# A change to a kernel

A Trainium2 kernel in Tile for eight cores. Each change is traced through the code before it is run; then its result is given, and at the end why.

## The inputs

From the reference program:

~~~python
D_MODEL = 4096
BATCH = 1
SEQ = 256
DEPTH = 2
HEAD_DIM = 128
GRID_W = 64
Q_BLOCK = 128
NORM_EPS = 1e-6
NEG_INF = -1e30
A_HEADS = 16
A_KV_HEADS = 4
ROPE_THETA = 10000.0
B_HEADS = 16
NA_ROWS_MAX = 8
NA_COLS = 16
C_HEADS = 32
C_KV_HEADS = 8
C_WINDOW = 128
A_Q = A_HEADS * HEAD_DIM
A_KV = A_KV_HEADS * HEAD_DIM
B_W = B_HEADS * HEAD_DIM
AB_WIDTH = A_Q + B_W
AB_IN = A_Q + 2 * A_KV + 3 * B_W + AB_WIDTH
C_Q = C_HEADS * HEAD_DIM
C_KV = C_KV_HEADS * HEAD_DIM
C_IN = C_Q + 2 * C_KV + C_Q
N_EVEN = (DEPTH + 1) // 2
N_ODD = DEPTH // 2
kernel_name = "hybrid_gqa_natten_swa_gated_encoder"
_drawn_inputs = setup_float32
def setup_float32(seed: int = 0) -> dict:
    key = jax.random.key(0)
    ks = jax.random.split(key, 12)
    f32 = jnp.float32
    x = jax.random.normal(ks[0], (BATCH, SEQ, D_MODEL), f32)
    norm_w = 1.0 + 0.02 * jax.random.normal(ks[1], (DEPTH, D_MODEL), f32)
    w_in_ab = jax.random.normal(ks[2], (N_EVEN, D_MODEL, AB_IN), f32) * D_MODEL ** -0.5
    w_out_ab = jax.random.normal(ks[3], (N_EVEN, AB_WIDTH, D_MODEL), f32) * AB_WIDTH ** -0.5
    q_norm_a = 1.0 + 0.02 * jax.random.normal(ks[4], (N_EVEN, HEAD_DIM), f32)
    k_norm_a = 1.0 + 0.02 * jax.random.normal(ks[5], (N_EVEN, HEAD_DIM), f32)
    rpb_b = 0.1 * jax.random.normal(ks[6], (N_EVEN, B_HEADS, 2 * NA_ROWS_MAX - 1, 2 * NA_COLS - 1), f32)
    w_in_c = jax.random.normal(ks[7], (N_ODD, D_MODEL, C_IN), f32) * D_MODEL ** -0.5
    w_out_c = jax.random.normal(ks[8], (N_ODD, C_Q, D_MODEL), f32) * C_Q ** -0.5
    sink_c = 0.5 * jax.random.normal(ks[9], (N_ODD, C_HEADS), f32)
    final_norm_w = 1.0 + 0.02 * jax.random.normal(ks[10], (D_MODEL,), f32)
    return {"x": x, "norm_w": norm_w, "w_in_ab": w_in_ab, "w_out_ab": w_out_ab,
            "q_norm_a": q_norm_a, "k_norm_a": k_norm_a, "rpb_b": rpb_b,
            "w_in_c": w_in_c, "w_out_c": w_out_c, "sink_c": sink_c,
            "final_norm_w": final_norm_w}
def setup_float32(seed=0):
    import zlib
    import numpy as np
    out = dict(_drawn_inputs(seed))
    spreads = {}
    factors = {'norm_w': 8.0,
     'q_norm_a': 8.0,
     'k_norm_a': 8.0,
     'rpb_b': 7.11,
     'sink_c': 5.417,
     'final_norm_w': 2.852}
    for name, (base, spread) in spreads.items():
        noise = np.random.default_rng([zlib.crc32(name.encode()), seed]).standard_normal(out[name].shape)
        drawn = base * np.exp(spread * noise) if base else spread * noise
        out[name] = __import__('jax').numpy.asarray(drawn.astype(out[name].dtype))
    for name, factor in factors.items():
        out[name] = (out[name] * factor).astype(out[name].dtype)
    return out
def setup_inputs():
    return {k: jnp.asarray(v).astype(jnp.bfloat16) for k, v in setup_float32(0).items()}
~~~

## The kernel

This version passes the check below. Parts that the changes do not touch are left out, as marked.

~~~python
import math
import numpy as np
import ml_dtypes
from concourse import mybir, bass
F32 = mybir.dt.float32
BF = mybir.dt.bfloat16
I32 = mybir.dt.int32
F16 = mybir.dt.float16
FR = mybir.dt.float32r
S16 = 1.0 / 16
ACT = mybir.ActivationFunctionType
OP = mybir.AluOpType
AX = mybir.AxisListType
D = 4096
# ... lines 15 to 27 left out
def _tables():
# ... lines 29 to 35 left out
    ident = np.eye(128, dtype=np.float32)
# ... lines 37 to 43 left out
    kc = np.arange(64)
    nmask = np.where((kc[None, :] >= cs[:, None]) & (kc[None, :] < cs[:, None] + 16), 0.0, NEG).astype(np.float32)
    negd = np.zeros((128, 2, 256), np.float32)
# ... lines 47 to 52 left out
def kernel(tc, ins, outs):
# ... lines 54 to 59 left out
    pid = nc.partition_id()
# ... lines 61 to 63 left out
    w_c = ins["w_in_c"][0]
    wo_ab = ins["w_out_ab"][0]
    wo_c = ins["w_out_c"][0]
    out = outs[0]
    with tc.sbuf_pool(name="cst", bufs=1) as cst, tc.sbuf_pool(name="wp", bufs=7) as wp, \
# ... lines 69 to 72 left out
        ident = ident_t[:]
# ... lines 74 to 76 left out
        rev, negd = cb[:, 0:128], cb[:, 128:640]
        nwr2 = cst.tile([6, 128], BF, name="nwr2")
        cf = cst.tile([128, 192], F32, name="cf")
        nmask = cf[:, 128:192]
        ident_ft = cst.tile([128, 128], F32, name="ident_ft")
        ident_f = ident_ft[:]
        ones_bf = cst.tile([128, 128], BF, name="ones_bf")
        nc.vector.memset(ones_bf[:], 1.0)
        ident_h = cst.tile([128, 128], F16, name="ident_h")
        nc.vector.tensor_copy(ident_h[:], ident)
        nc.gpsimd.tensor_copy(ident_f, ident)
        ones_h = cst.tile([128, 1], F16, name="ones_h")
# ... lines 89 to 95 left out
        def pst(shape, dt, tag, nm):
            return ps.tile(shape, dt, name=nm, tag=tag)
        def rsqrt_small(dst, ssum, n, scl):
            v = wk.tile([128, n], F32, name="nr_v", tag="nr_v%d" % n)
            nc.vector.tensor_scalar(out=v[:], in0=ssum, scalar1=scl, scalar2=EPS, op0=OP.mult, op1=OP.add)
            ib = wk.tile([128, n], I32, name="nr_i", tag="nr_i%d" % n)
            nc.vector.tensor_scalar(out=ib[:], in0=v[:].bitcast(I32), scalar1=1, scalar2=None, op0=OP.logical_shift_right)
            y = wk.tile([128, n], F32, name="nr_y", tag="nr_y%d" % n)
            nc.vector.tensor_scalar(out=y[:].bitcast(I32), in0=ib[:], scalar1=-1.0, scalar2=float(0x5F3759DF), op0=OP.mult, op1=OP.add)
            t = wk.tile([128, n], F32, name="nr_t", tag="nr_t%d" % n)
            for it in range(3):
                nc.vector.tensor_tensor(out=t[:], in0=y[:], in1=y[:], op=OP.mult)
                nc.vector.scalar_tensor_tensor(out=t[:], in0=t[:], scalar=-0.5, in1=v[:], op0=OP.mult, op1=OP.mult)
                nc.vector.scalar_tensor_tensor(out=(dst if it == 2 else y[:]), in0=t[:], scalar=1.5, in1=y[:], op0=OP.add, op1=OP.mult)
        def bcast_cols(col, dst, nm):
            pb = pst([128, 256], F32, "att", "pb_" + nm)
            for tb in range(2):
                dg = wk.tile([128, 128], F32, name="dg", tag="th")
                nc.vector.tensor_scalar(out=dg[:], in0=ident_f, scalar1=col[:, tb:tb + 1], scalar2=None, op0=OP.mult)
                nc.tensor.matmul(pb[:, tb * 128:(tb + 1) * 128], lhsT=ones_f[:], rhs=dg[:], start=True, stop=True)
# ... lines 116 to 122 stand in the diff
                hs_.append(t)
                for k in range(0, 16, step):
# ... lines 125 to 146 stand in the diff
                def gather(dst, src, sem, cc=cc):
                    inc = cc.remote_dma_broadcast_einops(dst, src, remote_sem=sem, repeat=AG)
                    cc.wait_inc(sem, inc, acquire=[dst])
# ... lines 150 to 159 stand in the diff
                        nc.sync.dma_start(out=hv[nm, c // 4][:, c % 4 * 4:c % 4 * 4 + 4, :],
                                          in_=w_ab[c * 512:(c + 1) * 512, bass.ds(pid * 256 + oB + 2048 * i, 256)].rearrange("(t p) f -> p t f", p=128))
                wvb = lambda k, c0, n=128: hv["vb", k // 16][:, k % 16, c0:c0 + n]
                wqb = lambda: None
                wkb = lambda: None
                wqb.chunk = lambda c: hv["qb", c // 4][:, c % 4 * 4:c % 4 * 4 + 4, :]
                wkb.chunk = lambda c: hv["kb", c // 4][:, c % 4 * 4:c % 4 * 4 + 4, :]
                wrq, wrk = [], []
                nc.sync.dma_start(out=cf[:], in_=c_f32[:, :])
                nc.sync.dma_start(out=cb[:], in_=c_bf[:, 128:768])
                nc.sync.dma_start(out=nwr2[0:4, :], in_=ins["norm_w"][1, bass.ds(pid * 512, 512)].rearrange("(t p) -> t p", p=128))
                nc.sync.dma_start(out=nwr2[4:5, :], in_=ins["q_norm_a"][:, :])
                nc.sync.dma_start(out=nwr2[5:6, :], in_=ins["k_norm_a"][:, :])
                rp = cst.tile([128, 2, 2, 256], BF, name="rp", tag="S2a")
                rtab = ins["rpb_b"][0]
                def load_rp(r):
                    for h in range(2):
                        src = bass.AP(tensor=rtab.tensor, offset=rtab.offset + h * 465 + (7 - r) * 31 + 15 - 63,
                                      ap=[[1, 64], [31, 4], [1, 64]])
                        nc.sync.dma_start(
                            out=rp[(r % 2) * 64:(r % 2) * 64 + 64, h, r // 2, :].rearrange("p (a b) -> p a b", a=4), in_=src)
                wkv_t = big.tile([128, 32, 128], BF, name="wkv", tag="K")
                for k in range(0, 32, 8):
                    nc.sync.dma_start(out=wkv_t[:, k:k + 8, :], in_=w_ab[k * 128:(k + 8) * 128, bass.ds(pid * 128 + 2048, 128)].rearrange("(t p) f -> p t f", p=128))
                    load_rp(k // 8)
                wkv = lambda k, c0, n=128: wkv_t[:, k, c0:c0 + n]
                wqa = wblock("qa", w_ab, bass.ds(pid * 256, 256))
                oG = 2048 + 1024 + 6144
                xs = cst.tile([128, 2, 512], BF, name="xs", tag="S2b")
                nc.sync.dma_start(out=xs[:], in_=x[:, bass.ds(pid * 512, 512)].rearrange("(b p) f -> p b f", p=128))
                slp = cst.tile([128, 4], F32, name="slp")
                nc.sync.dma_start(out=slp[:], in_=c_sl[bass.ds(pid, 1), :, :].rearrange("a p f -> (a p) f"))
                snk_b = cst.tile([128, 4], BF, name="snk_b")
                nc.sync.dma_start(out=snk_b[:], in_=ins["sink_c"][0:1, :].to_broadcast([128, 4]))
                fwb = cst.tile([128, 512], BF, name="fwb")
                nc.sync.dma_start(out=fwb[:], in_=ins["final_norm_w"][None, :].to_broadcast([128, 512]))
                wgB = wblock("gB", w_ab, bass.ds(pid * 256 + oG + 2048, 256))
                wgA = wblock("gA", w_ab, bass.ds(pid * 256 + oG, 256))
                wo1 = {}
# ... lines 199 to 241 stand in the diff
                            eng.tensor_copy(t_[:, i:i + 2, :], wsrc.chunk(c)[:, i:i + 2, :])
                        dst.append(t_)
# ... lines 244 to 263 stand in the diff
                rsqrt_small(rs1[:], tot[:], 2, 1.0 / D)
                rb1 = cst.tile([128, 256], F32, name="rb1")
                bcast_cols(rs1, rb1[:], "x")
                rb1g = cst.tile([128, 256], F32, name="rb1g")
                nc.vector.tensor_scalar(out=rb1g[:], in0=rb1[:], scalar1=16.0, scalar2=None, op0=OP.mult)
                rs1g = cst.tile([128, 2], F32, name="rs1g")
                nc.vector.tensor_scalar(out=rs1g[:], in0=rs1[:], scalar1=16.0, scalar2=None, op0=OP.mult)
                rb1x2 = rb1[:].unsqueeze(1).to_broadcast([128, 2, 256])
                btab = cst.tile([128, 2, 2, 256], F32, name="btab", tag="S4")
                for h in range(2):
                    pbt = pst([128, 2, 256], F32, "att", "pbt")
                    for qb in range(2):
                        nc.tensor.matmul(pbt[:, qb, :], lhsT=rev, rhs=rp[:, h, qb, :], start=True, stop=True)
                    for qb in range(2):
                        nc.vector.scalar_tensor_tensor(out=btab[:, h, qb, :].rearrange("p (a b) -> p a b", a=4), in0=pbt[:, qb, :].rearrange("p (a b) -> p a b", a=4), scalar=1.0 / SCALE, in1=nmask.unsqueeze(1).to_broadcast([128, 4, 64]), op0=OP.mult, op1=OP.add)
                qbT = cst.tile([128, 2, 256], F32, name="qbT", tag="S1a")
                kbT = cst.tile([128, 2, 256], F32, name="kbT", tag="S1b")
                vb = cst.tile([128, 2, 256], F16, name="vb")
                nc.vector.tensor_tensor(out=qbT[:], in0=acc_q[:], in1=rb1x2, op=OP.mult)
                nc.vector.tensor_tensor(out=kbT[:], in0=acc_k[:], in1=rb1x2, op=OP.mult)
                for tb in range(2):
                    nc.scalar.activation(out=vb[:, tb, :], in_=acc_v[:, tb, :], func=ACT.Copy, scale=rs1g[:, tb:tb + 1])
                def unit(w, c0, rhs_of, ks, nm, accs=None, start=True, stop=True):
                    a = accs if accs is not None else pst([128, 256], F32, "acc", nm)
                    for i, k in enumerate(ks):
                        nc.tensor.matmul(a[:], lhsT=w(k, c0), rhs=rhs_of(k),
                                         start=start and i == 0, stop=stop and i == len(ks) - 1)
                    return a
                xk = lambda k: xT[:, k, :]
                def scores(qT, kT, nm):
                    s = pst([128, 2, 256], F32, "att", "s_" + nm)
                    for qb in range(2):
                        nc.tensor.matmul(s[:, qb, :], lhsT=qT[:, qb * 128:(qb + 1) * 128], rhs=kT, start=True, stop=True)
                    return s
                def softmax_tab(s, tab, sink=None):
                    sp = wk.tile([128, 2, 256], F32, name="sp", tag="sp")
                    m = wk.tile([128, 2], F32, name="m", tag="m")
                    for qb in range(2):
                        nc.vector.tensor_tensor_reduce(out=sp[:, qb, :], in0=s[:, qb, :], in1=tab[:, qb, :], scale=SCALE,
# ... lines 303 to 305 left out
                    nc.vector.tensor_scalar(out=nb[:], in0=m[:], scalar1=-1.0, scalar2=None, op0=OP.mult)
                    return exp_norm(sp, nb, None, sink)
                def exp_norm(sp, nb, sc, sink=None):
                    p = wk.tile([128, 2, 256], F16, name="p", tag="p")
                    sm = wk.tile([128, 2], F32, name="sm", tag="sm")
                    for qb in range(2):
                        nc.scalar.activation(out=p[:, qb, :], in_=sp[:, qb, :], func=ACT.Exp, bias=nb[:, qb:qb + 1],
                                             scale=(1.0 if sc is None else sc[:, qb:qb + 1]), accum_out=sm[:, qb:qb + 1])
                    if sink is not None:
                        es = wk.tile([128, 2], F32, name="es", tag="es")
                        nc.scalar.activation(out=es[:], in_=nb[:], func=ACT.Exp, bias=sink, scale=1.0)
                        nc.vector.tensor_tensor(out=sm[:], in0=sm[:], in1=es[:], op=OP.add)
                    ri = wk.tile([128, 2], F32, name="ri", tag="ri")
                    nc.vector.reciprocal(ri[:], sm[:])
                    for qb in range(2):
                        nc.vector.tensor_scalar(out=p[:, qb, :], in0=p[:, qb, :], scalar1=ri[:, qb:qb + 1], scalar2=None, op0=OP.mult)
                    return p
                def pvt_(p, nm):
                    pt = pst([128, 2, 256], F16, "att", "pt_" + nm)
# ... lines 325 to 327 left out
                    pts = wk.tile([128, 2, 256], F16, name="pts", tag="pts")
                    nc.vector.tensor_copy(pts[:], pt[:])
                    return pts
                def pvo(pts, vsl, nm):
                    o = pst([128, 256], F32, "att", "o_" + nm)
                    for kb in range(2):
                        nc.tensor.matmul(o[:], lhsT=vsl(kb), rhs=pts[:, kb, :], start=kb == 0, stop=kb == 1)
                    os_ = wk.tile([128, 256], F32, name="os", tag="os", bufs=3)
                    nc.scalar.copy(os_[:], o[:])
                    return os_
                def gated(a, rb, o, ydst):
                    g = wk.tile([128, 256], F32, name="g", tag="g")
                    nc.vector.tensor_tensor(out=g[:], in0=a[:], in1=rb, op=OP.mult)
                    th = wk.tile([128, 256], F32, name="th", tag="th")
# ... lines 342 to 359 stand in the diff
                sB = [scores(qbT[:, h, :], kbT[:, h, :], "B%d" % h) for h in range(2)]
                pB = [softmax_tab(sB[h], btab[:, h]) for h in range(2)]
                ptB, oBt = {}, {}
                def after_q(i):
                    if i == 5:
                        ptB[0] = pvt_(pB[0], "B0")
                    elif i == 6:
                        ptB[1] = pvt_(pB[1], "B1")
# ... lines 368 to 385 stand in the diff
                vpid = nc.vector.partition_id()
                nc.vector.tensor_copy(kz[:], ev_kv[:, bass.ds(vpid // 2, 1), :].rearrange("p a f -> p (a f)"))
                nc.vector.tensor_copy(vz[:], ev_kv[:, bass.ds(vpid // 2 + 4, 1), :].rearrange("p a f -> p (a f)"))
                for b in range(4):
                    nc.gpsimd.tensor_copy(ks_[b * 32:b * 32 + 32, :], kz[(b ^ 1) * 32:(b ^ 1) * 32 + 32, :])
                sqq = cst.tile([128, 3, 256], F16, name="sqq")
                nc.scalar.activation(out=sqq[:, 2, :], in_=kz[:], func=ACT.Square, scale=S16)
                qz = cst.tile([128, 2, 256], F32, name="qz")
                qs_ = cst.tile([128, 2, 256], F32, name="qs_", tag="S1a")
                for h in range(2):
                    nc.vector.tensor_tensor(out=qz[:, h, :], in0=a_q[h][:], in1=rb1[:], op=OP.mult)
                nc.scalar.activation(out=sqq[:, 0:2, :], in_=qz[:], func=ACT.Square, scale=S16)
                for b in range(4):
                    eng = nc.gpsimd.tensor_copy if b % 2 else nc.scalar.copy
                    eng(qs_[b * 32:b * 32 + 32, :, :], qz[(b ^ 1) * 32:(b ^ 1) * 32 + 32, :, :])
                a_g = {}
                def unit_h(w, c0, nm, mids):
                    a = pst([128, 256], F32, "acc", nm)
                    for q in range(4):
                        for f in mids.get(q, ()):
                            f()
                        unit(w, c0, xk, range(q * 8, q * 8 + 8), nm, accs=a, start=q == 0, stop=q == 3)
# ... lines 408 to 411 left out
                va = cst.tile([128, 2, 128], F16, name="va")
                qr = cst.tile([128, 2, 256], F32, name="qr")
                kr = cst.tile([128, 256], F32, name="kr")
                def v_tok():
                    pvt = pst([128, 2, 128], F16, "att", "pvt")
                    for tb in range(2):
                        nc.tensor.transpose(pvt[:, tb, :], vz[:, tb * 128:(tb + 1) * 128], ident_h[:])
                    nc.scalar.copy(va[:], pvt[:])
                def head_ms():
                    pss = pst([128, 3, 2], F32, "att", "pss")
                    for i in range(3):
                        for tb in range(2):
# ... lines 424 to 426 left out
                def rope():
# ... lines 428 to 431 left out
                    nc.vector.tensor_tensor(out=t4[:], in0=ks_[:], in1=sw[:, 1, :], op=OP.mult)
                    nc.vector.tensor_tensor(out=t3[:], in0=t3[:], in1=t4[:], op=OP.add)
                    nc.vector.tensor_tensor(out=kr[:], in0=t3[:], in1=rkb[:], op=OP.mult)
                    t1 = wk.tile([128, 2, 256], F32, name="t1", tag="sp")
                    t2 = wk.tile([128, 2, 256], F32, name="t2", tag="sp")
                    nc.vector.tensor_tensor(out=t1[:], in0=qz[:], in1=cw[:, 0:1, :].to_broadcast([128, 2, 256]), op=OP.mult)
                    nc.vector.tensor_tensor(out=t2[:], in0=qs_[:], in1=sw[:, 0:1, :].to_broadcast([128, 2, 256]), op=OP.mult)
                    nc.vector.tensor_tensor(out=qr[:], in0=t1[:], in1=t2[:], op=OP.add)
                a_g["B0"] = unit_h(wgB, 0, "a_gB0", {1: [v_tok], 2: [head_ms]})
            y1 = big.tile([128, 2, 8, 512], F16, name="y1", tag="B")
            yB, yA = y1[:, 0], y1[:, 1]
            with tc.collective(replica_groups=GROUP, shared_outs=[y1[:]], sems=2) as cc:
                s_yB, s_yA = cc.sems
                ysB = cst.tile([128, 2, 256], F16, name="ysB")
# ... lines 446 to 448 left out
                gather(yB, ysB[:].rearrange("p a f -> p (a f)"), s_yB, cc)
                sA = [scores(qr[:, h, :], kr[:], "A%d" % h) for h in range(2)]
                pA = []
                for h in range(2):
                    m = wk.tile([128, 2], F32, name="m", tag="m")
                    nc.vector.tensor_reduce(out=m[:], in_=sA[h][:], axis=AX.X, op=OP.max)
                    nb = wk.tile([128, 2], F32, name="nb", tag="nb")
                    nc.vector.scalar_tensor_tensor(out=nb[:], in0=m[:], scalar=-1.0, in1=scq[:, h * 2:h * 2 + 2], op0=OP.mult, op1=OP.mult)
                    pA.append(exp_norm(sA[h], nb, scq[:, h * 2:h * 2 + 2]))
                x0T = cst.tile([128, 4, 256], BF, name="x0T")
                def resid():
                    px0 = pst([128, 4, 256], BF, "att", "px0")
                    for u in range(4):
                        for tb in range(2):
                            nc.tensor.transpose(px0[:, u, tb * 128:(tb + 1) * 128], xs[:, tb, u * 128:(u + 1) * 128], ident)
                    nc.scalar.copy(x0T[:], px0[:])
                ptA, oAt = {}, {}
                vA = lambda kb: va[:, kb, :]
                def ptA_(h):
                    ptA[h] = pvt_(pA[h], "A%d" % h)
                def oA_(h):
# ... lines 470 to 476 stand in the diff
            hg = big.tile([128, 4, 8, 256], F16, name="hg", tag="A")
            ssg = big.tile([128, 8, 2], F32, name="ssg")
            with tc.collective(replica_groups=GROUP, shared_outs=[hg[:], ssg[:]], sems=5) as cc:
                s_h0, s_h1, s_h2, s_h3, s_ss = cc.sems
                yk = lambda k: y1[:, 1 - k // 16, k % 16 // 2, (k % 2) * 256:(k % 2) * 256 + 256]
                a_o = [unit(wo1f, u * 128, yk, range(16, 32), "a_o%d" % u, stop=False) for u in range(4)]
                x1T = cst.tile([128, 4, 256], F32, name="x1T", tag="S4")
                hs = cst.tile([128, 4, 256], F16, name="hs", tag="S2a")
                sq1 = cst.tile([128, 4, 256], BF, name="sq1", tag="S2b")
                pss2 = None
                for u in range(4):
                    unit(wo1f, u * 128, yk, range(16), "x", accs=a_o[u], start=False)
                    nc.vector.scalar_tensor_tensor(out=x1T[:, u, :], in0=a_o[u][:], scalar=16.0, in1=x0T[:, u, :], op0=OP.mult, op1=OP.add)
                    nc.vector.tensor_scalar(out=hs[:, u, :], in0=x1T[:, u, :], scalar1=nwc[:, 32 + u:33 + u], scalar2=S16, op0=OP.mult, op1=OP.mult)
                    nc.scalar.activation(out=sq1[:, u, :], in_=x1T[:, u, :], func=ACT.Square)
                    if u == 0:
                        gather(hg[:, 0], hs[:, 0, :], s_h0, cc)
                    elif u == 1:
                        gather(hg[:, 1], hs[:, 1, :], s_h1, cc)
                    elif u == 3:
                        gather(hg[:, 2], hs[:, 2, :], s_h2, cc)
                        gather(hg[:, 3], hs[:, 3, :], s_h3, cc)
                def hk(r, u):
                    return hg[:, u, r, :]
                b_kv = pst([128, 2, 256], F32, "acc", "b_kv")
                b_q = [pst([128, 2, 256], F32, "acc", "b_q%d" % i) for i in range(2)]
                def kvpart(r, u, first, last):
                    k = 4 * r + u
                    nc.tensor.matmul(b_kv[:, 0, :], lhsT=wkc(k, 0), rhs=hk(r, u), start=first, stop=last, skip_group_check=True)
                    for tb in range(2):
                        nc.tensor.matmul(b_kv[:, 1, tb * 128:(tb + 1) * 128], lhsT=hk(r, u)[:, tb * 128:(tb + 1) * 128], rhs=wkc(k, 128),
                                         start=False, stop=last, skip_group_check=True)
                def qpart(r, u, i, first, last):
                    k = 4 * r + u
# ... lines 511 to 550 stand in the diff
                nc.vector.tensor_tensor(out=kc[:], in0=b_kv[:, 0, :], in1=rb2[:], op=OP.mult)
# ... lines 552 to 559 stand in the diff
                s_y = cc.sems
# ... lines 561 to 567 stand in the diff
                def pt_(h, p):
                    return lambda: ptC.__setitem__(h, pvt_(p, "C%d" % h))
                def o_(h):
                    return lambda: oC.__setitem__(h, pvo(ptC[h], vs, "C%d" % h))
                def gates(i, mids):
                    a = pst([128, 256], F32, "acc", "b_g%d" % i)
                    for q in range(4):
                        for f in mids.get(q, ()):
# ... lines 576 to 586 stand in the diff
                gated(g0, rb2[:], oC[0], ys2[:, 0, :])
                gated(g1, rb2[:], oC[1], ys2[:, 1, :])
                gather(y2[0], ys2[:, 0:2, :].rearrange("p a f -> p (a f)"), s_y[0], cc)
                p2, p3 = smx(sC[2], 2), smx(sC[3], 3)
                g2 = gates(2, {3: [pt_(2, p2)]})
                g3 = gates(3, {0: [pt_(3, p3)], 1: [o_(2)], 2: [o_(3)]})
                gated(g2, rb2[:], oC[2], ys2[:, 2, :])
                gated(g3, rb2[:], oC[3], ys2[:, 3, :])
                gather(y2[1], ys2[:, 2:4, :].rearrange("p a f -> p (a f)"), s_y[1], cc)
            fint = big.tile([128, 2, 8, 257], F32, name="fint", tag="A")
            fin = [fint[:, i] for i in range(2)]
            with tc.collective(replica_groups=GROUP, shared_outs=[fint[:]], sems=2) as cc:
                s_f = cc.sems
                po = [pst([128, 512], F32, "acc", "po%d" % tb) for tb in range(2)]
                def outp(half, tb):
                    for r in range(8):
                        for j in range(2):
                            nc.tensor.matmul(po[tb][:], lhsT=y2[half][:, r, j * 256 + tb * 128:j * 256 + tb * 128 + 128], rhs=w2[half * 2 + j][:, r, :],
                                             start=half == 0 and r == 0 and j == 0, stop=half == 1 and r == 7 and j == 1)
                outp(0, 0)
                outp(0, 1)
                for tb in range(2):
                    outp(1, tb)
                    x2 = wk.tile([128, 512], F32, name="x2", tag="sp")
                    nc.vector.scalar_tensor_tensor(out=x2[:], in0=po[tb][:], scalar=16.0, in1=x1n[:, tb, :], op0=OP.mult, op1=OP.add)
                    fs = wk.tile([128, 257], F32, name="fs", tag="g")
                    junk = wk.tile([128, 512], BF, name="junk", tag="th")
                    nc.scalar.activation(out=junk[:], in_=x2[:], func=ACT.Square, accum_out=fs[:, 256:257])
                    nc.vector.tensor_tensor(out=fs[:, 0:256].bitcast(BF), in0=x2[:], in1=fwb[:], op=OP.mult)
                    gather(fin[tb], fs[:], s_f[tb], cc)
                for tb in range(2):
                    tf = wk.tile([128, 1], F32, name="tf", tag="tf")
                    nc.vector.tensor_reduce(out=tf[:], in_=fin[tb][:, :, 256:257].rearrange("p r a -> p (r a)"), axis=AX.X, op=OP.add)
                    rt = wk.tile([128, 1], F32, name="rt", tag="rt")
                    nc.scalar.activation(out=rt[:], in_=tf[:], func=ACT.Sqrt, scale=1.0 / D, bias=eps_t[:])
                    rf = wk.tile([128, 1], F32, name="rf", tag="rf")
                    nc.vector.reciprocal(rf[:], rt[:])
                    ob = wp.tile([128, 8, 512], BF, name="ob", tag="w")
# ... lines 625 to 627 left out
~~~

## The check

Each version is built for the chip and then run in the instruction-level simulator with its race detector on. The run must end, and the outputs must be finite and agree with the reference within bounds. A version can fail by a data race, a semaphore race, a deadlock, NaN or inf, wrong values, a read of memory that it has not written, or a refusal by the build. The simulator fills memory that was never written with NaN and refuses most reads of bytes that still belong to an earlier tile. Tile gives a tile its slot at its first write; tiles of one tag take their slots in the order in which the code first writes them, while other ready work may be reordered; a deadlock over slots is found when the kernel is built.

## Change 1, to the kernel above

~~~diff
--- before.py
+++ after.py
@@ -116,7 +116,7 @@
             nc.vector.tensor_copy(dst, pb[:])
         def wtile(nm):
             return wp.tile([128, 16, 256], BF, name="w_" + nm, tag="w")
-        def wblock(nm, src, col, step=8):
+        def wblock(nm, src, col, step=4):
             hs_ = []
             for half in range(2):
                 t = wtile(nm)
@@ -125,22 +125,25 @@
                     lo = (half * 16 + k) * 128
                     nc.sync.dma_start(out=t[:, k:k + step, :], in_=src[lo:lo + step * 128, col].rearrange("(t p) f -> p t f", p=128))
             return lambda k, c0, n=128, nk=None: (hs_[k // 16][:, k % 16, c0:c0 + n] if nk is None else hs_[k // 16][:, k % 16:k % 16 + nk, c0:c0 + n])
-        def wblock_u(nm, src, cols):
+        def wblock_u(nm, src, half, cols, step=4):
             sv = src.rearrange("(r u p) f -> p r u f", r=8, u=4)
-            hs_ = []
-            for half in range(2):
-                t = wp.tile([128, 2, 8, 256], BF, name="w_" + nm, tag="w")
-                hs_.append(t)
-                for u in range(2):
-                    off = 0
-                    for col, n in cols:
-                        nc.sync.dma_start(out=t[:, u, :, off:off + n], in_=sv[:, :, half * 2 + u, col])
-                        off += n
-            return lambda k, c0, n=128: hs_[(k % 4) // 2][:, k % 2, k // 4, c0:c0 + n]
+            t = wp.tile([128, 2, 8, 256], BF, name="w_" + nm, tag="w")
+            for u in range(2):
+                off = 0
+                for col, n in cols:
+                    for r in range(0, 8, step):
+                        nc.sync.dma_start(out=t[:, u, r:r + step, off:off + n], in_=sv[:, r:r + step, half * 2 + u, col])
+                    off += n
+            return t
         xT = big.tile([128, 32, 256], F16, name="xT", tag="A")
         xTr = big.tile([128, 32, 256], FR, name="xTr", tag="B")
         ev_kv = big.tile([128, 8, 256], F32, name="ev_kv")
         AG = "R p f -> S p R f"
+        ysA = cst.tile([128, 2, 256], F16, name="ysA")
+        held = cst.tile([1, 8], F16, name="held")
+        holds = [ysA[0:1, 1, 0:8]]
+        def hold(i):
+            nc.sync.dma_start(out=held[:], in_=holds[i])
         with tc.manual_schedule(engines={PE, PEng}):
             with tc.collective(replica_groups=GROUP, shared_outs=[ev_kv[:]], sems=1) as cc:
                 s_kv, = cc.sems
@@ -150,10 +153,15 @@
                 oB = 2048 + 1024
                 xn = []
                 hv = {}
-                for c in range(8):
+                def load_x(c):
                     xc = wk.tile([128, 2, 512], BF, name="xc", tag="xc", bufs=4)
                     xn.append(xc)
                     nc.sync.dma_start(out=xc[:], in_=x[:, c * 512:(c + 1) * 512].rearrange("(b p) f -> p b f", p=128))
+                load_x(0)
+                load_x(1)
+                for c in range(8):
+                    if c > 1:
+                        load_x(c)
                     for i, nm in ((2, "vb"), (0, "qb"), (1, "kb")):
                         if c % 4 == 0:
                             hv[nm, c // 4] = wtile(nm)
@@ -199,43 +207,54 @@
                 for q in (2, 3, 0, 1):
                     t_ = wp.tile([128, 8, 512], BF, name="w_o1", tag="w")
                     wo1[q] = t_
-                    for k in range(0, 8, 4):
+                    for k in range(0, 8, 2):
                         lo = (q * 8 + k) * 128
-                        nc.sync.dma_start(out=t_[:, k:k + 4, :], in_=wo_ab[lo:lo + 512, :].rearrange("(t p) f -> p t f", p=128))
+                        nc.sync.dma_start(out=t_[:, k:k + 2, :], in_=wo_ab[lo:lo + 256, :].rearrange("(t p) f -> p t f", p=128))
                 wo1f = lambda k, c0, n=128: wo1[k // 8][:, k % 8, c0:c0 + n]
-                wkc = wblock_u("kc", w_c, [(bass.ds(pid * 128 + 4096, 128), 128), (bass.ds(pid * 128 + 5120, 128), 128)])
-                wq = [wblock_u("q%d" % i, w_c, [(bass.ds(pid * 512 + 256 * i, 256), 256)]) for i in range(2)]
-                wg = [wblock_u("g%d" % i, w_c, [(bass.ds(pid * 512 + 6144 + 256 * i, 256), 256)]) for i in range(2)]
+                hold(0)
+                cols_c = [[(bass.ds(pid * 128 + 4096, 128), 128), (bass.ds(pid * 128 + 5120, 128), 128)]]
+                cols_c += [[(bass.ds(pid * 512 + 256 * i, 256), 256)] for i in range(2)]
+                wc_h = [[], [], []]
+                for half in range(2):
+                    for b in range(3):
+                        wc_h[b].append(wblock_u("c%d" % b, w_c, half, cols_c[b], step=8 if b == 0 else 4))
+                def halves(hs_):
+                    return lambda k, c0, n=128: hs_[(k % 4) // 2][:, k % 2, k // 4, c0:c0 + n]
+                wkc, wq = halves(wc_h[0]), [halves(wc_h[1]), halves(wc_h[2])]
+                wg = [halves([wblock_u("g%d" % i, w_c, half, [(bass.ds(pid * 512 + 6144 + 256 * i, 256), 256)]) for half in range(2)]) for i in range(2)]
                 woc = wo_c.rearrange("(r j p) f -> p r j f", r=8, j=4)
                 w2 = []
                 for j in range(4):
                     t_ = wp.tile([128, 8, 512], BF, name="w_o2", tag="w")
                     w2.append(t_)
-                    for r in range(0, 8, 4):
-                        nc.sync.dma_start(out=t_[:, r:r + 4, :], in_=woc[:, r:r + 4, j, :])
+                    for r in range(0, 8, 2):
+                        nc.sync.dma_start(out=t_[:, r:r + 2, :], in_=woc[:, r:r + 2, j, :])
                 nwc = cst.tile([128, 38], F32, name="nwc")
                 pw = pst([128, 128], F32, "att", "pw")
-                for i in range(28):
+                for i in range(22):
                     nc.tensor.matmul(pw[:], lhsT=ones_bf[:], rhs=ones_bf[:], start=True, stop=True)
                 def nw_cols(src, n, off):
                     pnw = pst([128, n], BF, "att", "pnw")
                     nc.tensor.transpose(pnw[:], src[:], ident_t[0:n, 0:n])
                     nc.vector.tensor_copy(nwc[:, off:off + n], pnw[:])
                 nw_cols(nwr, 32, 0)
+                nwS = cst.tile([128, 32], F32, name="nwS")
+                nc.vector.tensor_scalar(out=nwS[:], in0=nwc[:, 0:32], scalar1=S16, scalar2=None, op0=OP.mult)
                 ssx = cst.tile([128, 2, 8], F32, name="ssx")
                 acc_q = pst([128, 2, 256], F32, "acc", "acc_q")
                 acc_k = pst([128, 2, 256], F32, "acc", "acc_k")
                 acc_v = pst([128, 2, 256], F32, "acc", "acc_v")
                 def xpose(c):
-                    px = pst([128, 4, 256], BF, "att", "px")
-                    for k in range(4):
-                        for tb in range(2):
-                            nc.tensor.transpose(px[:, k, tb * 128:(tb + 1) * 128], xn[c][:, tb, k * 128:(k + 1) * 128], ident)
                     for i in range(0, 4, 2):
+                        px = pst([128, 2, 256], BF, "att", "px")
+                        for k in range(2):
+                            for tb in range(2):
+                                nc.tensor.transpose(px[:, k, tb * 128:(tb + 1) * 128], xn[c][:, tb, (i + k) * 128:(i + k + 1) * 128], ident)
                         k0 = c * 4 + i
-                        nc.vector.tensor_tensor(out=xTr[:, k0:k0 + 2, :], in0=px[:, i:i + 2, :],
+                        for k in range(2):
+                            nc.scalar.activation(out=xT[:, k0 + k, :], in_=px[:, k, :], func=ACT.Copy, scale=nwS[:, k0 + k:k0 + k + 1])
+                        nc.vector.tensor_tensor(out=xTr[:, k0:k0 + 2, :], in0=px[:],
                                                 in1=nwc[:, k0:k0 + 2].unsqueeze(2).to_broadcast([128, 2, 256]), op=OP.mult)
-                        nc.scalar.activation(out=xT[:, k0:k0 + 2, :], in_=xTr[:, k0:k0 + 2, :].bitcast(F32), func=ACT.Copy, scale=S16)
                     for eng, wsrc, dst in ((nc.gpsimd, wqb, wrq), (nc.vector, wkb, wrk)):
                         t_ = wk.tile([128, 4, 256], FR, name="wr", tag="wr", bufs=4)
                         for i in range(0, 4, 2):
@@ -244,20 +263,32 @@
                     for tb in range(2):
                         junk = wk.tile([128, 512], BF, name="junk", tag="th")
                         nc.scalar.activation(out=junk[:], in_=xn[c][:, tb, :], func=ACT.Square, accum_out=ssx[:, tb, c:c + 1])
-                def proj1(c):
+                def proj1v(c):
                     for k in range(c * 4, c * 4 + 4):
                         for u in range(2):
                             nc.tensor.matmul(acc_v[:, u, :], lhsT=xT[:, k, u * 128:(u + 1) * 128], rhs=wvb(k, 0, 256), start=k == 0 and u == 0, stop=k == 31, skip_group_check=True)
+                def proj1(c):
                     for k in range(c * 4, c * 4 + 4):
                         for acc, w_ in ((acc_q, wrq), (acc_k, wrk)):
                             for u in range(2):
                                 nc.tensor.matmul(acc[:, u, :], lhsT=w_[c][:, k % 4, u * 128:(u + 1) * 128], rhs=xTr[:, k, :], start=k == 0 and u == 0, stop=k == 31, skip_group_check=True)
                 xpose(0)
                 for c in range(8):
+                    proj1v(c)
                     if c < 7:
                         xpose(c + 1)
                     proj1(c)
                 nw_cols(nwr2, 6, 32)
+                cw = cst.tile([128, 2, 256], F32, name="cw", tag="S2c")
+                sw = cst.tile([128, 2, 256], F32, name="sw")
+                nsw = cst.tile([128, 2], F32, name="nsw")
+                for b in range(4):
+                    nc.gpsimd.tensor_copy(nsw[b * 32:b * 32 + 32, :], nwc[(b ^ 1) * 32:(b ^ 1) * 32 + 32, 36:38])
+                for i in range(2):
+                    for o, col, dst in ((0, nwc[:, 36 + i:37 + i], cw), (64, nsw[:, i:i + 1], sw)):
+                        for lo, src in ((0, cf[0:64, o:o + 4].unsqueeze(2)), (64, cf[64:128, o:o + 64].unsqueeze(1))):
+                            nc.scalar.activation(out=dst[lo:lo + 64, i, :].rearrange("p (a b) -> p a b", a=4), in_=src.to_broadcast([64, 4, 64]),
+                                                 func=ACT.Copy, scale=col[lo:lo + 64, :])
                 rs1 = cst.tile([128, 2], F32, name="rs1")
                 tot = cst.tile([128, 2], F32, name="tot")
                 nc.vector.tensor_reduce(out=tot[:], in_=ssx[:], axis=AX.X, op=OP.add)
@@ -342,18 +373,18 @@
                     nc.scalar.activation(out=th[:], in_=g[:], func=ACT.Tanh, scale=0.5)
                     nc.vector.scalar_tensor_tensor(out=g[:], in0=th[:], scalar=1.0, in1=g[:], op0=OP.add, op1=OP.mult)
                     nc.vector.scalar_tensor_tensor(out=ydst, in0=g[:], scalar=0.5 * S16, in1=o[:], op0=OP.mult, op1=OP.mult)
-                def unit_r(src_of, chunk, ncol, nm, after=lambda i: None):
+                def unit_r(src_of, chunk, ncol, nm, eng, after=lambda i: None):
                     accs = [pst([128, 256], F32, "acc", nm + str(u)) for u in range(ncol // 128)]
                     for i in range(32 // chunk):
                         t_ = wk.tile([128, chunk, ncol], FR, name="wr2", tag="wr", bufs=4)
-                        (nc.gpsimd if i % 2 else nc.vector).tensor_copy(t_[:], src_of(i))
+                        eng(i)(t_[:], src_of(i))
                         for k in range(chunk):
                             for u in range(ncol // 128):
                                 nc.tensor.matmul(accs[u][:], lhsT=t_[:, k, u * 128:(u + 1) * 128], rhs=xTr[:, i * chunk + k, :],
                                                  start=i == 0 and k == 0, stop=i == 32 // chunk - 1 and k == chunk - 1)
                         after(i)
                     return accs
-                a_kv, = unit_r(lambda i: wkv_t[:, i * 8:i * 8 + 8, :], 8, 128, "a_kv")
+                a_kv, = unit_r(lambda i: wkv_t[:, i * 8:i * 8 + 8, :], 8, 128, "a_kv", lambda i: (nc.gpsimd.tensor_copy, nc.scalar.copy)[i % 2])
                 kvs = cst.tile([128, 256], F32, name="kvs")
                 nc.vector.tensor_tensor(out=kvs[:], in0=a_kv[:], in1=rb1[:], op=OP.mult)
                 gather(ev_kv[:], kvs[:], s_kv)
@@ -368,18 +399,7 @@
                     elif i == 7:
                         for h in range(2):
                             oBt[h] = pvo(ptB[h], lambda kb, h=h: vb[:, kb, h * 128:(h + 1) * 128], "B%d" % h)
-                a_q = unit_r(lambda i: wqa(i * 4, 0, 256, 4), 4, 256, "a_q", after_q)
-                cw = cst.tile([128, 2, 256], F32, name="cw", tag="S2c")
-                sw = cst.tile([128, 2, 256], F32, name="sw")
-                nsw = cst.tile([128, 2], F32, name="nsw")
-                for b in range(4):
-                    nc.gpsimd.tensor_copy(nsw[b * 32:b * 32 + 32, :], nwc[(b ^ 1) * 32:(b ^ 1) * 32 + 32, 36:38])
-                for i in range(2):
-                    for o, col, dst in ((0, nwc[:, 36 + i:37 + i], cw), (64, nsw[:, i:i + 1], sw)):
-                        nc.gpsimd.tensor_scalar(out=dst[0:64, i, :].rearrange("p (a b) -> p a b", a=4), in0=cf[0:64, o:o + 4].unsqueeze(2).to_broadcast([64, 4, 64]),
-                                                scalar1=col[0:64, :], scalar2=None, op0=OP.mult)
-                        nc.gpsimd.tensor_scalar(out=dst[64:128, i, :].rearrange("p (a b) -> p a b", a=4), in0=cf[64:128, o:o + 64].unsqueeze(1).to_broadcast([64, 4, 64]),
-                                                scalar1=col[64:128, :], scalar2=None, op0=OP.mult)
+                a_q = unit_r(lambda i: wqa(i * 4, 0, 256, 4), 4, 256, "a_q", lambda i: (nc.vector.tensor_copy, nc.gpsimd.tensor_copy)[i % 2], after_q)
                 kz = cst.tile([128, 256], F32, name="kz")
                 ks_ = cst.tile([128, 256], F32, name="ks_", tag="S1b")
                 vz = cst.tile([128, 256], F16, name="vz")
@@ -470,7 +490,6 @@
                     oAt[h] = pvo(ptA[h], vA, "A%d" % h)
                 a_g["A0"] = unit_h(wgA, 0, "a_gA0", {1: [resid], 3: [lambda: ptA_(0)]})
                 a_g["A1"] = unit_h(wgA, 128, "a_gA1", {0: [lambda: ptA_(1)], 1: [lambda: oA_(0)], 2: [lambda: oA_(1)]})
-                ysA = cst.tile([128, 2, 256], F16, name="ysA")
                 for h in range(2):
                     gated(a_g["A%d" % h], rb1g[:], oAt[h], ysA[:, h, :])
                 gather(yA, ysA[:].rearrange("p a f -> p (a f)"), s_yA, cc)
@@ -511,40 +530,47 @@
                     for j in range(2):
                         nc.tensor.matmul(b_q[i][:, j, :], lhsT=wq[i](k, j * 128), rhs=hk(r, u),
                                          start=first and j == 0, stop=last, skip_group_check=True)
-                for us in ((0,), (1,), (2, 3)):
-                    ks = [(r, u) for u in us for r in range(8)]
-                    for (r, u) in ks:
-                        kvpart(r, u, (r, u) == (0, 0), (r, u) == (7, 3))
+                def kv_all(us):
+                    for u in us:
+                        for r in range(8):
+                            kvpart(r, u, (r, u) == (0, 0), (r, u) == (7, 3))
+                def q_all(i, us, rs=range(8)):
+                    for u in us:
+                        for r in rs:
+                            qpart(r, u, i, (r, u) == (0, 0), (r, u) == (7, 3))
+                kv_all((0,))
+                for i in range(2):
+                    q_all(i, (0,))
+                pss2 = pst([128, 2], F32, "att", "pss2")
+                for tb in range(2):
+                    for u in range(4):
+                        nc.tensor.matmul(pss2[:, tb:tb + 1], lhsT=sq1[:, u, tb * 128:(tb + 1) * 128], rhs=ones_bf[:, 0:1], start=u == 0, stop=u == 3)
+                sss = cst.tile([128, 2], F32, name="sss")
+                nc.vector.tensor_copy(sss[:], pss2[:])
+                gather(ssg[:], sss[:], s_ss, cc)
+                for u in (1,):
+                    kv_all((u,))
                     for i in range(2):
-                        for (r, u) in ks:
-                            qpart(r, u, i, (r, u) == (0, 0), (r, u) == (7, 3))
-                    if us == (0,):
-                        pss2 = pst([128, 2], F32, "att", "pss2")
-                        for tb in range(2):
-                            for u in range(4):
-                                nc.tensor.matmul(pss2[:, tb:tb + 1], lhsT=sq1[:, u, tb * 128:(tb + 1) * 128], rhs=ones_bf[:, 0:1], start=u == 0, stop=u == 3)
-                        sss = cst.tile([128, 2], F32, name="sss")
-                        nc.vector.tensor_copy(sss[:], pss2[:])
-                        gather(ssg[:], sss[:], s_ss, cc)
-                    if us == (1,):
-                        tot2 = cst.tile([128, 2], F32, name="tot2")
-                        nc.vector.tensor_reduce(out=tot2[:], in_=ssg[:].rearrange("p r b -> p b r"), axis=AX.X, op=OP.add)
-                        rs2 = cst.tile([128, 2], F32, name="rs2")
-                        rsqrt_small(rs2[:], tot2[:], 2, 1.0 / D)
-                        nc.vector.tensor_scalar(out=rs2[:], in0=rs2[:], scalar1=16.0, scalar2=None, op0=OP.mult)
-                        rb2 = cst.tile([128, 256], F32, name="rb2")
-                        bcast_cols(rs2, rb2[:], "x1")
-                        x1n = cst.tile([128, 2, 512], F32, name="x1n")
-                        for tb in range(2):
-                            pxn = pst([128, 512], F32, "att", "pxn")
-                            for u in range(4):
-                                nc.tensor.transpose(pxn[:, u * 128:(u + 1) * 128], x1T[:, u, tb * 128:(tb + 1) * 128], ident_f)
-                            nc.scalar.copy(x1n[:, tb, :], pxn[:])
-                        snk = cst.tile([128, 4], F32, name="snk")
-                        nc.vector.tensor_copy(snk[:], snk_b[:])
-                        ctab = big.tile([128, 4, 512], F32, name="ctab", tag="K")
-                        for h in range(4):
-                            nc.vector.tensor_scalar(out=ctab[:, h, :], in0=negd, scalar1=slp[:, h:h + 1], scalar2=None, op0=OP.mult)
+                        q_all(i, (u,))
+                kv_all((2, 3))
+                tot2 = cst.tile([128, 2], F32, name="tot2")
+                nc.vector.tensor_reduce(out=tot2[:], in_=ssg[:].rearrange("p r b -> p b r"), axis=AX.X, op=OP.add)
+                rs2 = cst.tile([128, 2], F32, name="rs2")
+                rsqrt_small(rs2[:], tot2[:], 2, 1.0 / D)
+                nc.vector.tensor_scalar(out=rs2[:], in0=rs2[:], scalar1=16.0, scalar2=None, op0=OP.mult)
+                rb2 = cst.tile([128, 256], F32, name="rb2")
+                bcast_cols(rs2, rb2[:], "x1")
+                x1n = cst.tile([128, 2, 512], F32, name="x1n")
+                for tb in range(2):
+                    pxn = pst([128, 512], F32, "att", "pxn")
+                    for u in range(4):
+                        nc.tensor.transpose(pxn[:, u * 128:(u + 1) * 128], x1T[:, u, tb * 128:(tb + 1) * 128], ident_f)
+                    nc.scalar.copy(x1n[:, tb, :], pxn[:])
+                snk = cst.tile([128, 4], F32, name="snk")
+                nc.vector.tensor_copy(snk[:], snk_b[:])
+                ctab = big.tile([128, 4, 512], F32, name="ctab", tag="K")
+                for h in range(4):
+                    nc.vector.tensor_scalar(out=ctab[:, h, :], in0=negd, scalar1=slp[:, h:h + 1], scalar2=None, op0=OP.mult)
                 rb2x2 = rb2[:].unsqueeze(1).to_broadcast([128, 2, 256])
                 kc = cst.tile([128, 256], F16, name="kc")
                 vc = cst.tile([128, 2, 128], F16, name="vc")
@@ -552,8 +578,15 @@
                 for tb in range(2):
                     nc.scalar.activation(out=vc[:, tb, :], in_=b_kv[:, 1, tb * 128:(tb + 1) * 128], func=ACT.Copy, scale=rs2[:, tb:tb + 1])
                 qc = [cst.tile([128, 2, 256], F16, name="qc%d" % i, tag="S1" + "ab"[i]) for i in range(2)]
-                for i in range(2):
-                    nc.vector.tensor_tensor(out=qc[i][:], in0=b_q[i][:], in1=rb2x2, op=OP.mult)
+                sc = lambda h: scores(qc[h // 2][:, h % 2, :], kc[:], "C%d" % h)
+                sC = {}
+                q_all(0, (2, 3))
+                nc.vector.tensor_tensor(out=qc[0][:], in0=b_q[0][:], in1=rb2x2, op=OP.mult)
+                q_all(1, (2,))
+                for h in range(2):
+                    sC[h] = sc(h)
+                q_all(1, (3,))
+                nc.vector.tensor_tensor(out=qc[1][:], in0=b_q[1][:], in1=rb2x2, op=OP.mult)
             y2t = big.tile([128, 2, 8, 512], F16, name="y2t", tag="B")
             y2 = [y2t[:, i] for i in range(2)]
             with tc.collective(replica_groups=GROUP, shared_outs=[y2t[:]], sems=2) as cc:
@@ -561,7 +594,6 @@
                 def hk_all(k):
                     return hk(k // 4, k % 4)
                 ys2 = cst.tile([128, 4, 256], F16, name="ys2", tag="S2c")
-                sc = lambda h: scores(qc[h // 2][:, h % 2, :], kc[:], "C%d" % h)
                 smx = lambda s, h: softmax_tab(s, ctab[:, h, :].rearrange("p (a b) -> p a b", a=2), snk[:, h:h + 1])
                 vs = lambda kb: vc[:, kb, :]
                 ptC, oC = {}, {}
@@ -576,11 +608,8 @@
                             f()
                         unit(wg[i // 2], (i % 2) * 128, hk_all, range(q * 8, q * 8 + 8), "g", accs=a, start=q == 0, stop=q == 3)
                     return a
-                sC = {}
                 def s_(h):
                     return lambda: sC.__setitem__(h, sc(h))
-                for h in range(2):
-                    sC[h] = sc(h)
                 p0, p1 = smx(sC[0], 0), smx(sC[1], 1)
                 g0 = gates(0, {3: [pt_(0, p0)]})
                 g1 = gates(1, {0: [pt_(1, p1)], 1: [o_(0)], 2: [o_(1), s_(2), s_(3)]})
~~~

### Trace

1. The diff, hunk by hunk.
- `wblock` default step 8 to 4: smaller DMAs into the "w" tiles of `wp`.
- `wblock_u` now makes one half per call and returns the tile. New tiles `ysA` and `held`, a list `holds`, and a function `hold`.
- `load_x` pulls two `xc` loads ahead.
- `wo1` loads in pieces of 2; `hold(0)`; a new first-write order for the w_c tiles; `w2` in pieces of 2; 22 warm-up matmuls; `nwS`; `xpose` uses two half-size `px` tiles (tag "att"), and `xT` is made from PSUM.
- `proj1` is split; `cw`, `sw`, `nsw` move up, with ScalarE writing `cw` and `sw`.
- `unit_r` takes an engine chooser; the old `cw`/`sw` block goes.
- The late `ysA = cst.tile(...)` goes.
- The layer-2 projections are re-ordered over `b_kv` and `b_q`; `qc` and two scores move before the y2 collective.

2. `wblock`, step 4: `for k in range(0, 16, step)` gives k = 0, 4, 8, 12, with lo = half*2048 + k*128. The last piece of half 1 has lo = 28*128 = 3584 and ends at row 4096. All 16 columns of each half are covered, so the bytes match the former two pieces.

3. `wblock_u`: for half 0, u 0, step 4, r = 0 and 4 write `t[:, 0, 0:4]` and `t[:, 0, 4:8]` from `sv[:, r:r+4, 0, col]`. For half 1, u 1 the source index is 3. The kc tile has two columns of 128, off 0 then 128, each as one piece of eight. `halves` reads `hs_[(k % 4) // 2][:, k % 2, k // 4]`: k = 0 gives half 0, u 0, r 0; k = 14 gives half 1, u 0, r 3; k = 31 gives half 1, u 1, r 7. Since k = 4r + u, the indices agree. `wc_h[b]` gets half 0 first and then half 1, as the closure expects.

4. `hold`. Which bytes does it read, and who has written them? The new lines are:
`ysA = cst.tile([128, 2, 256], F16, name="ysA")`,
`holds = [ysA[0:1, 1, 0:8]]`,
`nc.sync.dma_start(out=held[:], in_=holds[i])`.
The call `hold(0)` stands right after the `wo1` loads, while the first collective is being traced. The shapes agree: the source is [1, 8] in F16 and so is `held`.

5. Writers of `ysA`: the only printed one is `gated(a_g["A%d" % h], rb1g[:], oAt[h], ysA[:, h, :])`, whose last instruction writes `ydst`. It is traced far later, in the y1 collective, after `unit_h` for A0 and A1. The slice `[0:1, 1, 0:8]` is written at h = 1. Could a line left out write it earlier? The name was created only at the now removed late line, and the left-out lines are not in the diff, so no unchanged earlier line can have used that name.

6. Could the hold wait for that later write instead? Dependencies come from the access history at the moment an instruction is traced. At `hold(0)` that history has no write of `ysA`, so there is no read-after-write edge. The edge that arises is the reverse: the write in `gated` must follow the read by the DMA. `manual_schedule(engines={PE, PEng})` names engines whose order is fixed; nothing printed turns a read into a wait on a future write. The read therefore precedes its producer: on core after core, 16 bytes of partition 0 are fetched with nothing in them. `ysA` has no tag shared with another tile and no slot before its first write, so these are unwritten bytes, or a tile without a slot. That `held` is never used afterwards does not remove the read.

7. Would `hold` also make a slot cycle? The "w" tiles in first-write order: qb, kb, vb 1 to 6, qa 7 and 8, gB 9 and 10, gA 11 and 12, wo1 13 to 16. With seven slots, tile 16 needs tile 9 (gB) freed; gB is consumed before the A gates. The write of `ysA` then waits for the hold behind tile 16, which does not need `ysA`. No cycle.

8. The later tiles: c0, c1, c2 of half 0 are 17 to 19, of half 1 are 20 to 22. Tile 22 needs tile 15 (`wo1[0]`), read in the output projection before `kv_all((2, 3))`. wg 23 to 26 need 16 to 19, the last freed by `q_all(1, (1,))`, ahead of `gates`. w2 27 to 30 need 20 to 23; tile 23 (g0 half 0) is last read by `gates(1, ...)`, before `outp`. It drains.

9. `load_x`: chunks 0 and 1 first, then c = 2 to 7 inside the loop. `xn` gets index c in order, and with bufs=4 chunk 4 waits for chunk 0's transposes and squares. Those need `nwr`, whose load is left out; the load was needed by `xpose` before as well.

10. `xpose`: i = 0 then 2; `px[:, k]` takes columns (i + k)*128, and k0 = c*4 + i. For c = 7, i = 2, k0 = 30 and k0 + 1 = 31, inside `nwS` of 32 columns and `nwc` of 38. `nwS` is written after `nw_cols(nwr, 32, 0)` and before `xpose(0)`. ScalarE may read bf16 PSUM, and a [128,1] scale pointer is legal. Value x * w / 16 is the same up to rounding.

11. `proj1v`: the start at k = 0, u = 0 clears the bank of `acc_v`; the u = 1 columns then overwrite where the bit is clear, as the Trainium skill's PSUM page states. `proj1v(c)` needs `xT` of chunk c, made by the earlier `xpose`.

12. `cw`/`sw`: `nw_cols(nwr2, 6, 32)` precedes them, so `nwc[:, 36:38]` is written. ScalarE writes dst[0:64] and dst[64:128] with col taken from the same partitions. All four quarters are covered. Other users of tag S2c may lie in left-out lines; that is undecided here.

13. `unit_r` for `a_kv`: the copies alternate GpSimd and ScalarE, SBUF bf16 to a float32r tile, [128, 8, 128] both sides. Neither touches PSUM.

14. Layer 2: `kv_all((0,))` issues the start at (0, 0) and the stop at (7, 3) in `kv_all((2, 3))`. `q_all(0, (2, 3))` stops b_q[0] before `qc[0]` reads it; `q_all(1, (3,))` stops b_q[1] before `qc[1]`. `rb2`, `kc` and `vc` are written before `sc(0)`. `sC[0]`, `sC[1]` use only `qc[0]`. `sss` is gathered before `tot2` reads `ssg`.

15. Weighing: the arithmetic and slot order hold up. The read in `hold(0)` is certain on every schedule, because its sole writer is traced later and in fact waits for it. It is met early, before any second-collective result. The forecast is a read of never-written memory; less likely forms are a builder refusal of the unwritten tile or a stall over its slot.

Verdict before the run: it reads memory that it has not written, or goes out of bounds (chance of passing: 5 in 100).

### Result

The version read memory that it had not written, or went out of bounds.

~~~text
concourse.bass_interp.WorkerFailure: Worker process crashed during simulation: 1 (exit code 1), 2 (exit code 1), 3 (exit code 1), 4 (exit code 1), 5 (exit code 1), 6 (exit code 1), 7 (exit code 1), 8 (exit code 1)
Worker 1 raised RuntimeError: Attempt to read data for sbuf tensor ysA_140 (id: 21) accessed memory that's uninitialized
(The other workers' errors are in this exception's `raised`, and on stderr.)
~~~

## Trying a fix

Steps 4 to 6 found it: worker 1's message names `ysA_140` (id 21), the source of `hold(0)`, traced before both `gated` writes. The read must be traced after its writer; placing it behind the `gated` loop makes it wait for real data, where a memset would only feed it filler.

~~~diff
--- before.py
+++ after.py
@@ -212,5 +212,4 @@
                         nc.sync.dma_start(out=t_[:, k:k + 2, :], in_=wo_ab[lo:lo + 256, :].rearrange("(t p) f -> p t f", p=128))
                 wo1f = lambda k, c0, n=128: wo1[k // 8][:, k % 8, c0:c0 + n]
-                hold(0)
                 cols_c = [[(bass.ds(pid * 128 + 4096, 128), 128), (bass.ds(pid * 128 + 5120, 128), 128)]]
                 cols_c += [[(bass.ds(pid * 512 + 256 * i, 256), 256)] for i in range(2)]
@@ -493,4 +492,5 @@
                 for h in range(2):
                     gated(a_g["A%d" % h], rb1g[:], oAt[h], ysA[:, h, :])
+                hold(0)
                 gather(yA, ysA[:].rearrange("p a f -> p (a f)"), s_yA, cc)
             hg = big.tile([128, 4, 8, 256], F16, name="hg", tag="A")
~~~

Both halves of `ysA` are in the access history when the hold is traced, so its DMA waits for the `h` = 1 write. `held` has one writer and no reader, and the gather only reads `ysA`, so no new conflict arises. No tile is added. The remaining risk is a second fault hidden behind the early stop, in the earlier `cw` on tag S2c or the reordered projections, or a queue order the builder dislikes. Chance of passing: 85 in 100.

The patched version passed the check.

The run confirms that the read, once traced behind both `gated` writes, meets written bytes and that no second fault shows in the simulator; the patched version was not run on a chip. The patch cures the fault but gives up the hold's place ahead of the w_c, `wg` and `w2` loads. These are still traced before it, so none of them has to wait for it. Mending that would mean moving the loads behind the hold as well. No bytes link them to it, so even then it is the issuing queue's order that would have to hold them back.

## Why change 1 failed

The deciding rule is Tile's own: slot reuse apart, on account of a tile's bytes an access waits only for accesses that the tile's history already holds when it is traced. A read with no earlier write there waits for no write. Before the change no printed line read `ysA` ahead of its writers: the tile was made just above the `gated` loop, and the gather stood behind it.

On a chip (not run) the stale bytes would land in `held`, which this change introduces and no printed line reads, so outputs should not suffer; the hold would merely hold nothing for `ysA`.

The trace in hindsight. Step 6 decided it, with step 5. The recounts agree: 8 F16 elements are 16 bytes; tile 16 needs tile 9, tile 22 needs tile 15 (`wo1[0]`), tile 26 needs tile 19, tile 30 needs tile 23. Three clauses are false. The first is in step 1, which says that `qc` moves before the y2 collective, but the old code already made and wrote `qc` there. Only the two scores, with `sc` and `sC`, move ahead of it. Nothing later in the trace rests on that clause. Step 7 also names tiles 1 to 6 in the wrong order: the loop first writes vb, then qb, then kb. Its numbering from tile 7 on is unaffected. Step 9 says that the squares need `nwr`, but they read only `xn`; this does not touch the verdict.

The result settles step 15's side forms: the build accepted the tile and no stall over its slot came first. Step 15's "met early" is not shown, since the message gives no time. Step 7's release of gB rests partly on left-out lines, as the second B gate is not printed; step 9's `nwr` load does too. Step 12 looks for other S2c users only in left-out lines and misses a printed one: `ys2` has `tag="S2c"`. It is first written in the y2 collective, long after `rope`, the only printed reader of `cw`. The patched version still contains what steps 9 to 14 cleared, and it passed with all of it together.

To carry over. When a change adds a read of a tile, such as a dummy DMA meant to delay later loads, check that a writer of the bytes it reads is traced before it; in Tile a read traced first does not wait for the write and makes the write wait instead.
